# A change to a kernel

A Trainium2 kernel in Tile. Each change is traced through the code before it is run; then its result is given, and at the end why.

## The inputs

From the reference program:

~~~python
D_MODEL = 1024
BATCH = 1
SEQ = 1024
DEPTH = 1
CHUNK = 64
EPS = 1e-6
GLA_HEADS = 4
GLA_DK = 128
GLA_DV = 128
GLA_LOWRANK = 16
GLA_TAU = 16.0
GLA_QK = GLA_HEADS * GLA_DK
GLA_V = GLA_HEADS * GLA_DV
SGU_GROUPS = 4
SGU_GROUP_DIM = 128
SGU_BLOCK = 128
SGU_W = SGU_GROUPS * SGU_GROUP_DIM
PEER_HEADS = 8
PEER_DKEY = 256
PEER_NKEYS = 128
PEER_TOPK = 16
PEER_EXPERTS = PEER_NKEYS * PEER_NKEYS
PEER_TOKEN_BLOCK = 128
IN_COLS = (GLA_QK, GLA_QK, GLA_V, GLA_V, GLA_LOWRANK, SGU_W, SGU_W, D_MODEL, D_MODEL)
IN_WIDTH = sum(IN_COLS)
kernel_name = "hybrid_gla_sgu_peer_block"
_drawn_inputs = setup_inputs
def setup_inputs(seed: int = 0) -> dict:
    key = jax.random.key(seed)
    ks = jax.random.split(key, 24)
    f32 = jnp.float32
    L, D = DEPTH, D_MODEL
    nrm = lambda k, shape, scale: jax.random.normal(k, shape, f32) * scale
    return {
        "x": jax.random.normal(ks[0], (BATCH, SEQ, D), f32),
        "norm1_g": 1.0 + nrm(ks[1], (L, D), 0.02),
        "w_in": nrm(ks[2], (L, D, IN_WIDTH), D ** -0.5),
        "w_gate_up": nrm(ks[3], (L, GLA_LOWRANK, GLA_QK), GLA_LOWRANK ** -0.5),
        "b_gate": 1.0 + nrm(ks[4], (L, GLA_QK), 0.1),
        "gla_norm_g": 1.0 + nrm(ks[5], (L, GLA_V), 0.02),
        "sgu_ln_g": 1.0 + nrm(ks[6], (L, SGU_W), 0.02),
        "sgu_ln_b": nrm(ks[7], (L, SGU_W), 0.02),
        "sgu_w": nrm(ks[8], (L, SGU_GROUPS, SGU_BLOCK, SGU_BLOCK), 0.5 * SGU_BLOCK ** -0.5),
        "sgu_b": 1.0 + nrm(ks[9], (L, SGU_GROUPS, SGU_BLOCK), 0.02),
        "w_branch_a": nrm(ks[10], (L, GLA_V, D), GLA_V ** -0.5),
        "w_branch_b": nrm(ks[11], (L, SGU_W, D), SGU_W ** -0.5),
        "w_out": nrm(ks[12], (L, D, D), D ** -0.5),
        "norm2_g": 1.0 + nrm(ks[13], (L, D), 0.02),
        "peer_wq": nrm(ks[14], (L, D, PEER_HEADS * PEER_DKEY), D ** -0.5),
        "peer_k1": nrm(ks[15], (L, PEER_NKEYS, PEER_DKEY // 2), (PEER_DKEY // 2) ** -0.5),
        "peer_k2": nrm(ks[16], (L, PEER_NKEYS, PEER_DKEY // 2), (PEER_DKEY // 2) ** -0.5),
        "peer_u": nrm(ks[17], (L, PEER_EXPERTS, D), D ** -0.5),
        "peer_v": nrm(ks[18], (L, PEER_EXPERTS, D), PEER_HEADS ** -0.5),
        "final_g": 1.0 + nrm(ks[19], (D,), 0.02),
    }
def setup_inputs(seed=0):
    import zlib
    import numpy as np
    out = dict(_drawn_inputs(seed))
    spreads = {}
    factors = {'gla_norm_g': 64.664,
     'sgu_ln_g': 140.776,
     'sgu_ln_b': 138.804,
     'sgu_b': 65.345,
     'final_g': 22.737,
     'norm2_g': 20.09}
    for name, (base, spread) in spreads.items():
        noise = np.random.default_rng([zlib.crc32(name.encode()), seed]).standard_normal(out[name].shape)
        drawn = base * np.exp(spread * noise) if base else spread * noise
        out[name] = __import__('jax').numpy.asarray(drawn.astype(out[name].dtype))
    for name, factor in factors.items():
        out[name] = (out[name] * factor).astype(out[name].dtype)
    return out
~~~

## The kernel

This version passes the check below. Parts that the changes do not touch are left out, as marked.

~~~python
from contextlib import ExitStack
import concourse.bass as bass
import concourse.tile as tile
from concourse.ap import dram_disjoint_views
from concourse import mybir
from concourse.masks import make_identity
from concourse._compat import with_exitstack
F32 = mybir.dt.float32
F32R = mybir.dt.float32r
BF16 = mybir.dt.bfloat16
I32 = mybir.dt.int32
U32 = mybir.dt.uint32
# ... lines 13 to 17 left out
PSUM = bass.MemoryType.PSUM
DRAM = bass.MemoryType.DRAM
P = 128
T = 1024
D = 1024
DC = D // P
NBLK = T // P
EPS = 1e-6
HEADS = 8
TOPK = 16
HK = HEADS * TOPK
NEG = -3.0e38
GROUPS = ("ddd", "ddg", "gg")
HEAD = 24
GI = 3
# ... lines 33 to 38 left out
NCAND = sum(na * nb for _, na, nb in RECTS)
CH_SV, CH_K, CH_V, CH_R, CH_SU, CH_Q, CH_GA, CH_GB = 0, 4, 8, 12, 16, 20, 24, 32
@with_exitstack
def block_kernel(ctx: ExitStack, tc: tile.TileContext, a, out):
    nc = tc.nc
    kinds = "".join(GROUPS)
    DB = [b for b in range(NBLK) if kinds[b] == "d"]
    GB = [b for b in range(NBLK) if kinds[b] == "g"]
    NB = len(DB)
    TB = NB * P
    const = ctx.enter_context(tc.tile_pool(name="const", bufs=1))
    keep = ctx.enter_context(tc.tile_pool(name="keep", bufs=1))
# ... lines 51 to 59 stand in the diff
    eps_t = const.tile([P, 1], F32, name="eps_t")
    nc.vector.memset(eps_t, EPS)
    iota_f = const.tile([P, P], F32, name="iota_f")
    nc.gpsimd.iota(iota_f, pattern=[[1, P]], base=0, channel_multiplier=0,
                   allow_small_or_imprecise_dtypes=True)
    h_d = [dram.tile([P, D], F32, name=f"h_d{b}") for b in range(NBLK)]
    n2_d = [dram.tile([P, D], F32, name=f"n2_d{b}") for b in range(NBLK)]
    s_d = [dram.tile([P, 2 * HEADS, P], F32, name=f"s_d{b}") for b in range(NBLK)]
    idx_f, gate = {}, {}
    for b in range(NBLK):
        idx_f[b] = (fr if b in DB else keep).tile([P, HK], F32, name=f"idx_f{b}")
        gate[b] = keep.tile([P, HK], F32, name=f"gate{b}")
    g_d = {b: dram.tile([P * P, P], F32, name=f"g_d{b}") for b in DB}
# ... lines 73 to 79 stand in the diff
    S = {"state": state0}
    def mm_ps(name):
# ... lines 82 to 88 stand in the diff
        nc.vector.tensor_scalar(v, ss, scale, EPS, op0=ALU.mult, op1=ALU.add)
        s = pool.tile([P, n], F32, name=name + "s", tag=name + "s", bufs=2)
        nc.scalar.activation(s, v, AF.Sqrt)
        r = pool.tile([P, n], F32, name=name + "r", tag=name + "r", bufs=2)
        nc.vector.reciprocal(r, s)
        q = pool.tile([P, n], F32, name=name + "q", tag=name + "q", bufs=2)
        nc.vector.tensor_tensor(q, r, r, op=ALU.mult)
        nc.vector.tensor_tensor(q, q, v, op=ALU.mult)
# ... lines 97 to 105 stand in the diff
        for c0 in range(0, nch, 4):
            ps = sm_ps("tp")
            for c in range(4):
                nc.tensor.transpose(ps[:, c * P:(c + 1) * P], src[:, (c0 + c) * P:(c0 + c + 1) * P], ident)
# ... lines 110 to 122 stand in the diff
    nc.gpsimd.iota(dif, pattern=[[-1, P]], base=0, channel_multiplier=1,
                   allow_small_or_imprecise_dtypes=True)
    nc.vector.tensor_scalar(mask, dif, 0.0, None, op0=ALU.is_gt)
    nc.vector.memset(mask[64:128, 0:64], 0.0)
    ind = fr.tile([P, 2], F32, name="ind")
# ... lines 128 to 374 stand in the diff
        nc.vector.max_index(ix[:, 0:8], v[:, 0:8], s)
        s2 = tk.tile([P, P], F32, name="s2")
        nc.vector.match_replace(out=s2[:, :n], in_to_replace=v[:, 0:8], in_values=s, imm_value=NEG)
        nc.vector.max(v[:, 8:16], s2[:, :n])
        nc.vector.max_index(ix[:, 8:16], v[:, 8:16], s2[:, :n])
    def topk_steps(b):
        vals = tk.tile([P, HK], F32, name="vals")
        for h in range(HEADS):
            s = tk.tile([P, 2, P], F32, name="s")
            nc.sync.dma_start(s, s_d[b][:, 2 * h:2 * h + 2, :])
            v = tk.tile([P, 2, TOPK], F32, name="v")
            ix = tk.tile([P, 2, TOPK], U32, name="ix")
            for half in range(2):
                top16(v[:, half, :], ix[:, half, :], s[:, half, :])
            x = tk.tile([P, 2, TOPK], F32, name="xf")
            nc.vector.tensor_scalar(x[:, 0, :], ix[:, 0, :], 128.0, None, op0=ALU.mult)
# ... lines 391 to 407 left out
            for k in range(TOPK):
                junk = tk.tile([P, NCAND], F32, name="junk")
                nc.vector.scalar_tensor_tensor(
                    junk, iota_f[:, :NCAND], pf[:, k:k + 1], ci, op0=ALU.is_equal,
                    op1=ALU.mult, accum_out=idx_f[b][:, h * TOPK + k:h * TOPK + k + 1])
            yield 2.5
        g = gate[b].rearrange("p (h k) -> p h k", h=HEADS)
        vb = vals.rearrange("p (h k) -> p h k", h=HEADS)
        nc.vector.tensor_tensor(g, vb, vb[:, :, 0:1].to_broadcast([P, HEADS, TOPK]), op=ALU.subtract)
        nc.scalar.activation(gate[b], gate[b], AF.Exp)
        sm = tk.tile([P, HEADS], F32, name="sm")
        nc.vector.tensor_reduce(sm, g, axis=AX.X, op=ALU.add)
        rc = tk.tile([P, HEADS], F32, name="rc")
        nc.vector.reciprocal(rc, sm)
        nc.vector.tensor_tensor(g, g, rc.unsqueeze(2).to_broadcast([P, HEADS, TOPK]), op=ALU.mult)
        yield 1.0
    def zero_fill():
        for b in DB:
# ... lines 426 to 433 stand in the diff
        before = []
        for h in range(HEADS):
            adds = []
            for k in range(TOPK):
                c = h * TOPK + k
                add = nc.gpsimd.indirect_dma_start(out=g_v[b][k].rearrange("e (t o) -> (e t) o", o=1),
                                                   out_offset=bass.IndirectOffsetOnAxis(ap=sx[:, c:c + 1], axis=0),
                                                   in_=gate[b][:, c:c + 1], in_offset=None, compute_op=ALU.add).ins
                if k == 0:
                    for x in before:
                        tc.add_manual_dep(add, x.name, SYNC, reason="adds of the head before")
                else:
                    tc.add_manual_dep(add, adds[0].name, NOSYNC, reason="behind the first add of the head")
                adds.append(add)
            before = adds
            yield 16.8
    def finish(pool, b, acc, fg):
        o = pool.tile([P, D], F32, name="fo", tag="fo", bufs=2)
        rms_rows(pool, acc, fg, o, "rf")
        nc.sync.dma_start(out[b * P:(b + 1) * P, :], o)
    last = {}
    def paced(ins):
        if "act" in last:
            tc.add_manual_dep(ins.ins, last["act"].name, SYNC, reason="pace")
    def queued(ins, engine):
        if engine in last:
            tc.add_manual_dep(ins.ins, last[engine].name, NOSYNC, reason="pace")
    def gather_steps(gat):
# ... lines 462 to 465 left out
        def u_steps(b):
            ii = gat.tile([P, HK], I32, name="ii", bufs=2)
            nc.vector.tensor_copy(ii, idx_f[b])
            n2 = gat.tile([P, D], F32, name="gn2")
# ... lines 470 to 472 left out
            def dot():
                u, k = us.pop(0)
                queued(nc.vector.scalar_tensor_tensor(u, u, 1.0, n2, op0=ALU.mult, op1=ALU.mult,
                                                      accum_out=hv[:, k:k + 1]), "dve")
            for k in range(HK):
                u = gat.tile([P, D], F32, name="gu", bufs=3)
                paced(nc.gpsimd.indirect_dma_start(out=u, out_offset=None, in_=a["pu"],
                                                   in_offset=bass.IndirectOffsetOnAxis(ap=ii[:, k:k + 1], axis=0)))
                us.append((u, k))
# ... lines 482 to 486 left out
            w = gat.tile([P, HK], F32, name="w")
            nc.scalar.activation(w, hv, AF.Gelu_apprx_tanh)
            nc.vector.tensor_tensor(w, w, gate[b], op=ALU.mult)
            tp = sm_ps("wtp")
            nc.tensor.transpose(tp[:, 0:P], idx_f[b], ident)
            nc.tensor.transpose(tp[:, P:2 * P], w, ident)
            iT = gat.tile([P, P], I32, name="iT", bufs=2)
            nc.scalar.activation(iT, tp[:, 0:P], AF.Copy)
            wT = gat.tile([P, 32, 4], F32, name="wT", bufs=2)
            nc.scalar.activation(wT.rearrange("p t g -> p g t"), tp[:, P:2 * P].rearrange("p (g t) -> p g t", g=4),
                                 AF.Copy)
            ws[b] = (iT, wT)
# ... lines 499 to 505 stand in the diff
                for dh in range(2):
                    for g in range(4):
                        queued(nc.tensor.matmul(acc[32 * g:32 * g + 32, dh, :], z[:, g, 31 - r:63 - r],
                                                vs[g][:, dh * 512:(dh + 1) * 512], start=r == 0, stop=r == 31,
                                                tile_position=(0, 32 * g)), "pe")
            prev = None
            for r in range(32):
                vs = []
                for g in range(4):
                    v = gat.tile([P, D], F32, name="gv", bufs=GVB)
# ... lines 516 to 518 left out
                    vs.append(v)
                    yield 1.46
                if prev is not None:
# ... lines 522 to 525 left out
            res = gat.tile([P, D], F32, name="gres", tag="gu", bufs=3)
            nc.sync.dma_start(res, h_d[b])
            nc.vector.tensor_tensor(res, res, acc.rearrange("p a d -> p (a d)"), op=ALU.add)
# ... lines 529 to 534 left out
        for b in GB:
            its = [v_steps(b)] + ([tu_steps(b + 1)] if b + 1 in GB else [])
# ... lines 537 to 557 left out
    def pump(us):
        for q in queues:
            q.run(us)
    def drain():
        while any(q.its for q in queues):
            pump(10.0)
    def dense(pump, q_scat):
        TP = TB // 2 if TB > 512 else TB
        NP = TB // TP
        with tc.tile_pool(name="dn", bufs=1) as dn:
            nh = dn.tile([P, DC, TB], F32R, name="dnh")
            nl = dn.tile([P, DC, TB], F32R, name="dnl")
            acc = [dn.tile([P, D], F32, name=f"dacc{b}") for b in range(NB)]
            for bb in range(NB):
                n2 = dn.tile([P, D], F32, name="dn2", tag="raw", bufs=3)
                nc.sync.dma_start(n2, n2_d[DB[bb]])
                bl = slice(bb * P, (bb + 1) * P)
                transpose_split(n2, nh[:, :, bl], nl[:, :, bl], DC)
                nc.sync.dma_start(acc[bb], h_d[DB[bb]])
            def split(dst, src):
                raw = dn.tile([P, D], F32, name="raw", tag="raw", bufs=3)
                nc.sync.dma_start(raw, src)
                hi = dn.tile([P, D], F32R, name=dst + "h", tag=dst + "h", bufs=2 if dst == "u" else GI)
                lo = dn.tile([P, D], F32R, name=dst + "l", tag=dst + "l", bufs=2 if dst == "u" else GI)
# ... lines 582 to 600 left out
            def gated(i, A):
                G = dn.tile([P, NB, P], F32, name="G", bufs=2)
# ... lines 603 to 610 left out
            def v_phase(group):
                for b in range(NB):
                    bl = slice(b * P, (b + 1) * P)
# ... lines 614 to 626 left out
            while q_scat.its:
                q_scat.run(10.0)
            prev, cur = None, []
            for i in range(P):
# ... lines 631 to 636 left out
                if not cur and prev is not None:
                    v_phase(prev)
                vh, vl = split("v", a["pv"][i * P:(i + 1) * P, :])
                cur.append((ah, al, vh, vl))
# ... lines 641 to 643 left out
            for b in range(NB):
                nc.sync.dma_start(h_d[DB[b]], acc[b])
    def topk_then_scatter(bs):
        for b in bs:
# ... lines 648 to 665 stand in the diff
        drain()
    with tc.tile_pool(name="fin", bufs=2) as fin:
        fg = bcast_row(fin, a["gf"], D, "fg")
        for b in DB + GB:
            x = fin.tile([P, D], F32, name="fx")
            nc.sync.dma_start(x, h_d[b])
            finish(fin, b, x, fg)
def layouts(i):
# ... lines 674 to 676 left out
    def chunks(w):
        n = w.shape[1] // P
        return c(w.reshape(DC, P, n, P).transpose(2, 1, 0, 3))
    r = {k: np.asarray(v) for k, v in i.items()}
    w = r["w_in"][0]
    q, k, v, rr, al, su, sv, ga, gb = np.split(w, np.cumsum([512, 512, 512, 512, 16, 512, 512, 1024])[:8], axis=1)
    wt = chunks(np.concatenate([sv, k, v, rr, su, q, ga, gb], axis=1))
    wab = np.concatenate([r["w_branch_a"][0], r["w_branch_b"][0]], axis=0)
# ... lines 685 to 719 left out
~~~

## The check

Each version is built for the chip and then run in the instruction-level simulator with its race detector on. The run must end, and the outputs must be finite and agree with the reference within bounds. A version can fail by a data race, a semaphore race, a deadlock, NaN or inf, wrong values, a read of memory that it has not written, or a refusal by the build. The simulator fills memory that was never written with NaN and refuses most reads of bytes that still belong to an earlier tile. Tile gives a tile its slot at its first write; tiles of one tag take their slots in the order in which the code first writes them, while other ready work may be reordered; a deadlock over slots is found when the kernel is built. The race detector takes semaphore waits and drains, with what follows from them, as order. Queue order serves between TensorE's matmuls and transposes, except in the row-tile case below; on another engine it does not order a compute instruction's write after an earlier compute instruction's read, whatever the distance. It also counts as data races, when nothing orders them, two engines on one PSUM bank and 32-partition quadrant, reads included; two matmuls from different row tiles of one tiling mode into one bank and quadrant; and two Pool instructions in which different Q7 cores both read or both write the same 16 partitions, the cores being counted from each operand's start partition. A wait on an engine's compute instruction covers its earlier compute instructions. Most reads of SBUF or PSUM bytes last written under another tensor's name are refused, padding included.

## Change 1, to the kernel above

~~~diff
--- before.py
+++ after.py
@@ -51,9 +51,8 @@
     tk = ctx.enter_context(tc.tile_pool(name="tk", bufs=1))
     dram = ctx.enter_context(tc.tile_pool(name="dram", bufs=1, space=DRAM))
     pmm = ctx.enter_context(tc.tile_pool(name="pmm", bufs=4, space=PSUM))
-    psm = ctx.enter_context(tc.tile_pool(name="psm", bufs=2, space=PSUM))
-    pgv = ctx.enter_context(tc.tile_pool(name="pgv", bufs=1, space=PSUM))
     fx0 = ctx.enter_context(ExitStack())
+    pools = {"sm": fx0.enter_context(tc.tile_pool(name="psm", bufs=4, space=PSUM))}
     fr = fx0.enter_context(tc.tile_pool(name="fr", bufs=1))
     ident = const.tile([P, P], F32, name="ident")
     make_identity(nc, ident)
@@ -73,7 +72,8 @@
     g_v = {b: dram_disjoint_views(g_d[b], TOPK) for b in DB}
     col = const.tile([P, 1], F32, name="col")
     nc.gpsimd.iota(col, pattern=[[0, 1]], base=0, channel_multiplier=1, allow_small_or_imprecise_dtypes=True)
-    zero = fr.tile([P, D], F32, name="zero")
+    ZW = 256
+    zero = fr.tile([P, ZW], F32, name="zero")
     nc.vector.memset(zero, 0.0)
     state0 = fr.tile([P, 4, P], F32, name="state", tag="state", bufs=2)
     nc.vector.memset(state0, 0.0)
@@ -82,7 +82,7 @@
         t = pmm.tile([P, 512], F32, name=name, tag="mm")
         return t
     def sm_ps(name):
-        t = psm.tile([P, 512], F32, name=name, tag="sm")
+        t = pools["sm"].tile([P, 512], F32, name=name, tag="sm")
         return t
     def rstd_of(pool, ss, scale, n, name):
         v = pool.tile([P, n], F32, name=name + "v", tag=name + "v", bufs=2)
@@ -97,9 +97,9 @@
         nc.vector.tensor_scalar(q, q, -0.5, 1.5, op0=ALU.mult, op1=ALU.add)
         nc.vector.tensor_tensor(r, r, q, op=ALU.mult)
         return r
-    def rms_rows(pool, x, g, o, name):
+    def rms_rows(pool, x, g, o, name, junk=None):
         ss = pool.tile([P, 1], F32, name=name + "ss", tag=name + "ss", bufs=2)
-        nc.scalar.activation(o, x, AF.Square, accum_out=ss)
+        nc.scalar.activation(o if junk is None else junk, x, AF.Square, accum_out=ss)
         r = rstd_of(pool, ss, 1.0 / D, 1, name)
         nc.vector.scalar_tensor_tensor(o, x, r, g, op0=ALU.mult, op1=ALU.mult)
     def transpose_split(src, hi, lo, nch):
@@ -110,13 +110,10 @@
             pv = ps.rearrange("p (c t) -> p c t", c=4)
             nc.scalar.activation(hi[:, c0:c0 + 4, :], pv, AF.Copy)
             nc.vector.tensor_tensor(lo[:, c0:c0 + 4, :], pv, hi[:, c0:c0 + 4, :].bitcast(F32), op=ALU.subtract)
-    def bcast_row(pool, src, n, name, tag=None):
-        t = pool.tile([P, n], F32, name=name, tag=tag or name)
-        nc.sync.dma_start(t, src.to_broadcast([P, n]))
-        return t
     kT = const.tile([P, 2, P], F32, name="kT")
     nc.sync.dma_start(kT, a["kT"])
-    wga = fr.tile([17, 512], F32, name="wga")
+    wgb = fr.tile([33, 512], F32, name="wgb")
+    wga = wgb[0:17, :]
     nc.sync.dma_start(wga, a["w_ga"])
     mask = fr.tile([P, P], F32, name="mask")
     dif = fr.tile([P, P], F32, name="dif")
@@ -128,247 +125,286 @@
     nc.vector.memset(ind, 0.0)
     nc.vector.memset(ind[0:64, 0:1], 1.0)
     nc.vector.memset(ind[64:128, 1:2], 1.0)
-    def front(g0, nb, pump):
-        TG = nb * P
-        with ExitStack() as fx:
-            fp = fx.enter_context(tc.tile_pool(name=f"fp{g0}", bufs=1))
-            wp = fx.enter_context(tc.tile_pool(name=f"wp{g0}", bufs=2))
-            wk = fx.enter_context(tc.tile_pool(name=f"wk{g0}", bufs=2))
-            def load_w(src, c0, n):
-                hi = wp.tile([P, DC, n * P], F32R, name="whi", tag="whi")
-                lo = wp.tile([P, DC, n * P], F32R, name="wlo", tag="wlo")
-                for j in range(n):
-                    raw = wp.tile([P, DC, P], F32, name="wraw", tag="wraw", bufs=2)
-                    nc.sync.dma_start(raw, src[c0 + j])
+    def bcast_row(pool, src, n, name, tag=None):
+        t = pool.tile([P, n], F32, name=name, tag=tag or name)
+        nc.sync.dma_start(t, src.to_broadcast([P, n]))
+        return t
+    wal = fr.tile([P, DC, 16], F32, name="wal")
+    nc.sync.dma_start(wal, a["walr"])
+    bs = wgb[32:33, :]
+    nc.sync.dma_start(bs, a["sgu_b"])
+    wsp = fr.tile([P, 4, P], F32, name="wsp")
+    nc.sync.dma_start(wsp, a["sgu_wT"])
+    nc.vector.memset(wsp[64:128, :, 0:64], 0.0)
+    ones = fr.tile([33, P], F32, name="ones")
+    nc.vector.memset(ones, 1.0)
+    ones1 = ones[32:33, :]
+    lng = bcast_row(fr, a["ln_g"], 512, "lng")
+    lnb = bcast_row(fr, a["ln_b"], 512, "lnb")
+    gout = bcast_row(fr, a["gla_g"], 512, "gout")
+    nc.vector.tensor_scalar(gout, gout, 0.5, None, op0=ALU.mult)
+    def front_all(groups, pump, after_first, after_group):
+        TGM = max(len(g) for g in groups) * P
+        fx = ExitStack()
+        fp = fx.enter_context(tc.tile_pool(name="fp", bufs=1))
+        wp = fx.enter_context(tc.tile_pool(name="wp", bufs=2))
+        wk = fx.enter_context(tc.tile_pool(name="wk", bufs=2))
+        def load_w(src, c0, n):
+            hi = wp.tile([P, DC, n * P], F32R, name="whi", tag="whi")
+            lo = wp.tile([P, DC, n * P], F32R, name="wlo", tag="wlo")
+            for j in range(n):
+                raw = wp.tile([P, DC, P], F32, name="wraw", tag="wraw", bufs=2)
+                nc.sync.dma_start(raw, src[c0 + j])
+                sl = slice(j * P, (j + 1) * P)
+                nc.scalar.activation(hi[:, :, sl], raw, AF.Copy)
+                nc.vector.tensor_tensor(lo[:, :, sl], raw, hi[:, :, sl].bitcast(F32), op=ALU.subtract)
+            return hi, lo
+        def mm3(ps, lh, ll, rh, rl, n, first=True, last=True):
+            for c in range(n):
+                nc.tensor.matmul(ps, lh(c), rh(c), start=first and c == 0, stop=False)
+                nc.tensor.matmul(ps, lh(c), rl(c), start=False, stop=False)
+                nc.tensor.matmul(ps, ll(c), rh(c), start=False, stop=last and c == n - 1)
+        def pair(name, tag, n, TG, bufs=1):
+            hi = fp.tile([P, n, TGM], F32R, name=name + "h", tag=tag + "h", bufs=bufs)
+            lo = fp.tile([P, n, TGM], F32R, name=name + "l", tag=tag + "l", bufs=bufs)
+            return hi[:, :, :TG], lo[:, :, :TG]
+        def proj_nat(G, src, c0, evac, m):
+            mh, ml = m
+            for half in range(2):
+                hi, lo = load_w(src, c0 + 2 * half, 2)
+                for b in range(G["nb"]):
+                    bl = slice(b * P, (b + 1) * P)
+                    ps = mm_ps("pn")
+                    mm3(ps[:, :256], lambda c: mh[:, c, bl], lambda c: ml[:, c, bl],
+                        lambda c: hi[:, c, :], lambda c: lo[:, c, :], DC)
+                    evac(b, slice(half * 256, (half + 1) * 256), ps[:, :256])
+        def proj_tr(G, src, c0, n, evac, m):
+            mh, ml = m
+            TG = G["TG"]
+            for c2 in range(0, n, 2):
+                hi, lo = load_w(src, c0 + c2, 2)
+                for j in range(2):
                     sl = slice(j * P, (j + 1) * P)
-                    nc.scalar.activation(hi[:, :, sl], raw, AF.Copy)
-                    nc.vector.tensor_tensor(lo[:, :, sl], raw, hi[:, :, sl].bitcast(F32), op=ALU.subtract)
-                return hi, lo
-            def mm3(ps, lh, ll, rh, rl, n, first=True, last=True):
-                for c in range(n):
-                    nc.tensor.matmul(ps, lh(c), rh(c), start=first and c == 0, stop=False)
-                    nc.tensor.matmul(ps, lh(c), rl(c), start=False, stop=False)
-                    nc.tensor.matmul(ps, ll(c), rh(c), start=False, stop=last and c == n - 1)
-            g1 = bcast_row(fp, a["g1"], D, "g1", tag="grow")
-            nh = fp.tile([P, DC, TG], F32R, name="nh", tag="nh")
-            nl = fp.tile([P, DC, TG], F32R, name="nl", tag="nl")
-            for b in range(nb):
-                xr = wk.tile([P, D], F32, name="xr", tag="row", bufs=3)
-                nc.sync.dma_start(xr, a["x"][(g0 + b) * P:(g0 + b + 1) * P, :])
-                n1 = wk.tile([P, D], F32, name="n1", tag="row", bufs=3)
+                    ps = mm_ps("pt")
+                    mm3(ps[:, :TG], lambda c: hi[:, c, sl], lambda c: lo[:, c, sl],
+                        lambda c: mh[:, c, :], lambda c: ml[:, c, :], DC)
+                    evac(c2 + j, ps[:, :TG])
+        def w5(name):
+            t = wk.tile([P, 512], F32, name=name, tag="w5", bufs=4)
+            return t
+        def row(name):
+            t = wk.tile([P, D], F32, name=name, tag="row", bufs=3)
+            return t
+        def per_block(G, name, tag):
+            return [fp.tile([P, 512], F32, name=name, tag=f"{tag}{b}") for b in range(G["nb"])]
+        def start_group(G):
+            G["n1"] = pair("n1", "n", DC, G["TG"], 2)
+            g1 = bcast_row(fp, a["g1"], D, "g1", "grow")
+            for b in range(G["nb"]):
+                t0 = (G["g0"] + b) * P
+                xr = row("xr")
+                nc.sync.dma_start(xr, a["x"][t0:t0 + P, :])
+                n1 = row("n1")
                 rms_rows(wk, xr, g1, n1, "r1")
                 bl = slice(b * P, (b + 1) * P)
-                transpose_split(n1, nh[:, :, bl], nl[:, :, bl], DC)
-            def proj_nat(c0, evac):
-                for half in range(2):
-                    hi, lo = load_w(a["wt"], c0 + 2 * half, 2)
-                    for b in range(nb):
-                        bl = slice(b * P, (b + 1) * P)
-                        ps = mm_ps("pn")
-                        mm3(ps[:, :256], lambda c: nh[:, c, bl], lambda c: nl[:, c, bl],
-                            lambda c: hi[:, c, :], lambda c: lo[:, c, :], DC)
-                        evac(b, half, ps[:, :256])
-            def proj_tr(src, c0, n, evac, mh=None, ml=None):
-                mh, ml = (nh, nl) if mh is None else (mh, ml)
-                for c2 in range(0, n, 2):
-                    hi, lo = load_w(src, c0 + c2, 2)
-                    for j in range(2):
-                        sl = slice(j * P, (j + 1) * P)
-                        ps = mm_ps("pt")
-                        mm3(ps[:, :TG], lambda c: hi[:, c, sl], lambda c: lo[:, c, sl],
-                            lambda c: mh[:, c, :], lambda c: ml[:, c, :], DC)
-                        evac(c2 + j, ps[:, :TG])
-            ybh = fp.tile([P, 4, TG], F32R, name="ybh", tag="ya")
-            ybl = fp.tile([P, 4, TG], F32R, name="ybl", tag="yb")
-            yah = fp.tile([P, 4, TG], F32R, name="yah", tag="yc")
-            yal = fp.tile([P, 4, TG], F32R, name="yal", tag="yd")
-            with tc.tile_pool(name=f"sg{g0}", bufs=1) as sg:
-                bs = sg.tile([1, 512], F32, name="bs")
-                nc.sync.dma_start(bs, a["sgu_b"])
-                wsp = sg.tile([P, 4, P], F32, name="wsp")
-                nc.sync.dma_start(wsp, a["sgu_wT"])
-                nc.vector.memset(wsp[64:128, :, 0:64], 0.0)
-                ones1 = sg.tile([1, P], F32, name="ones1")
-                nc.vector.memset(ones1, 1.0)
-                lng = bcast_row(sg, a["ln_g"], 512, "lng")
-                lnb = bcast_row(sg, a["ln_b"], 512, "lnb")
-                sv = [sg.tile([P, 512], F32, name=f"sv{b}") for b in range(nb)]
-                proj_nat(CH_SV, lambda b, half, ps: nc.scalar.activation(
-                    sv[b][:, half * 256:(half + 1) * 256], ps, AF.Gelu_apprx_tanh))
-                su = sg.tile([P, 4, TG], F32, name="su")
-                proj_tr(a["wt"], CH_SU, 4, lambda c, ps: nc.scalar.activation(
-                    su[:, c, :], ps, AF.Gelu_apprx_tanh))
-                for b in range(nb):
-                    st = wk.tile([P, 6], F32, name="st", tag="st")
-                    nc.vector.bn_stats(st, sv[b])
-                    mv = wk.tile([P, 2], F32, name="mv", tag="mv")
-                    nc.vector.bn_aggr(mv, st)
-                    r = rstd_of(wk, mv[:, 1:2], 1.0, 1, "rv")
-                    vn = wk.tile([P, 512], F32, name="vn", tag="w5", bufs=3)
-                    nc.vector.tensor_scalar(vn, sv[b], mv[:, 0:1], r, op0=ALU.subtract, op1=ALU.mult)
-                    nc.vector.tensor_tensor(vn, vn, lng, op=ALU.mult)
-                    nc.vector.tensor_tensor(vn, vn, lnb, op=ALU.add)
-                    ps = sm_ps("mix")
-                    nc.tensor.matmul(ps, ones1, bs, start=True, stop=False)
-                    for g in range(4):
-                        nc.tensor.matmul(ps[:, g * P:(g + 1) * P], vn[:, g * P:(g + 1) * P], wsp[:, g, :],
-                                         start=False, stop=g == 3)
-                    bl = slice(b * P, (b + 1) * P)
-                    yb = wk.tile([P, 4, P], F32, name="yb", tag="w5", bufs=3)
-                    nc.vector.tensor_tensor(yb, ps.rearrange("p (g t) -> p g t", g=4), su[:, :, bl], op=ALU.mult)
-                    nc.scalar.activation(ybh[:, :, bl], yb, AF.Copy)
-                    nc.vector.tensor_tensor(ybl[:, :, bl], yb, ybh[:, :, bl].bitcast(F32), op=ALU.subtract)
-                    pump(6)
-            with tc.tile_pool(name=f"gl{g0}", bufs=1) as gl:
-                gout = bcast_row(gl, a["gla_g"], 512, "gout")
-                nc.vector.tensor_scalar(gout, gout, 0.5, None, op0=ALU.mult)
-                alr = gl.tile([17, TG], F32, name="alr")
-                nc.vector.memset(alr, 1.0)
-                wal = gl.tile([P, DC, 16], F32, name="wal")
-                nc.sync.dma_start(wal, a["walr"])
-                wah = wp.tile([P, DC, P], F32R, name="wah", tag="whi")
-                wall = wp.tile([P, DC, P], F32R, name="wall", tag="wlo")
-                nc.scalar.activation(wah, nh[:, :, 0:P].bitcast(F32), AF.Copy, scale=0.0)
-                nc.scalar.activation(wall, nh[:, :, 0:P].bitcast(F32), AF.Copy, scale=0.0)
-                nc.scalar.activation(wah[:, :, 0:16], wal, AF.Copy)
-                nc.vector.tensor_tensor(wall[:, :, 0:16], wal, wah[:, :, 0:16].bitcast(F32), op=ALU.subtract)
-                ps = mm_ps("pa")
-                mm3(ps[:, :TG], lambda c: wah[:, c, :], lambda c: wall[:, c, :],
-                    lambda c: nh[:, c, :], lambda c: nl[:, c, :], DC)
-                nc.scalar.activation(alr[0:16, :], ps[0:16, :TG], AF.Copy)
-                qT = gl.tile([P, 4, TG], F32, name="qT")
-                proj_tr(a["wt"], CH_Q, 4, lambda c, ps: nc.scalar.activation(
-                    qT[:, c, :], ps, AF.Copy, scale=float(P) ** -0.5))
-                kn = [gl.tile([P, 512], F32, name=f"kn{b}") for b in range(nb)]
-                vv = [gl.tile([P, 512], F32, name=f"vv{b}") for b in range(nb)]
-                rs = [gl.tile([P, 512], F32, name=f"rs{b}") for b in range(nb)]
-                proj_nat(CH_K, lambda b, half, ps: nc.scalar.activation(
-                    kn[b][:, half * 256:(half + 1) * 256], ps, AF.Copy))
-                proj_nat(CH_V, lambda b, half, ps: nc.scalar.activation(
-                    vv[b][:, half * 256:(half + 1) * 256], ps, AF.Copy))
-                def r_evac(b, half, ps):
-                    sl = slice(half * 256, (half + 1) * 256)
-                    th = wk.tile([P, 256], F32, name="th", tag="th")
-                    nc.scalar.activation(th, ps, AF.Tanh, scale=0.5)
-                    nc.vector.scalar_tensor_tensor(rs[b][:, sl], th, 1.0, ps, op0=ALU.add, op1=ALU.mult)
-                    nc.vector.tensor_tensor(rs[b][:, sl], rs[b][:, sl], gout[:, sl], op=ALU.mult)
-                proj_nat(CH_R, r_evac)
-                for b in range(nb):
-                    bl = slice(b * P, (b + 1) * P)
-                    zp = sm_ps("zp")
-                    nc.tensor.matmul(zp, alr[:, bl], wga, start=True, stop=True)
-                    la = wk.tile([P, 512], F32, name="la", tag="w5", bufs=3)
-                    nc.scalar.activation(la, zp, AF.Abs)
-                    nc.scalar.activation(la, la, AF.Exp, scale=-1.0)
-                    nc.scalar.activation(la, la, AF.Ln, bias=1.0)
-                    nc.vector.scalar_tensor_tensor(la, zp, 0.0, la, op0=ALU.min, op1=ALU.subtract)
-                    sp = sm_ps("sp")
-                    nc.tensor.matmul(sp, mask, la, start=True, stop=True)
-                    kd = wk.tile([P, 512], F32, name="kd", tag="w5", bufs=3)
-                    nc.scalar.activation(kd, sp, AF.Exp, scale=1.0 / 16.0)
-                    nc.vector.tensor_tensor(kd, kd, kn[b], op=ALU.mult)
-                    tp = sm_ps("tot")
-                    for h in range(4):
-                        nc.tensor.matmul(tp[:, h * 2:h * 2 + 2], la[:, h * P:(h + 1) * P], ind,
-                                         start=True, stop=True)
-                    dec = wk.tile([P, 8], F32, name="dec", tag="dec")
-                    nc.scalar.activation(dec, tp[:, 0:8], AF.Exp, scale=1.0 / 16.0)
-                    op = sm_ps("op")
-                    for ch in range(2):
-                        c64 = slice(ch * 64, ch * 64 + 64)
-                        kv = sm_ps("kv")
-                        for h in range(4):
-                            nc.tensor.matmul(kv[:, h * P:(h + 1) * P], kd[c64, h * P:(h + 1) * P],
-                                             vv[b][c64, h * P:(h + 1) * P], start=True, stop=True)
-                        new = fr.tile([P, 4, P], F32, name="state", tag="state", bufs=2)
-                        for h in range(4):
-                            nc.vector.scalar_tensor_tensor(new[:, h, :], S["state"][:, h, :],
-                                                           dec[:, h * 2 + ch:h * 2 + ch + 1],
-                                                           kv[:, h * P:(h + 1) * P], op0=ALU.mult, op1=ALU.add)
-                        S["state"] = new
-                        for h in range(4):
-                            nc.tensor.matmul(op[c64, h * P:(h + 1) * P],
-                                             qT[:, h, b * P + ch * 64:b * P + ch * 64 + 64], new[:, h, :],
-                                             start=True, stop=True)
-                    ss = wk.tile([P, 4], F32, name="oss", tag="oss")
-                    ya = wk.tile([P, 512], F32, name="ya", tag="w5", bufs=3)
-                    for h in range(4):
-                        nc.scalar.activation(ya[:, h * P:(h + 1) * P], op[:, h * P:(h + 1) * P], AF.Square,
-                                             accum_out=ss[:, h:h + 1])
-                    r = rstd_of(wk, ss, 1.0 / P, 4, "ro")
-                    for h in range(4):
-                        hs = slice(h * P, (h + 1) * P)
-                        nc.vector.scalar_tensor_tensor(ya[:, hs], op[:, hs], r[:, h:h + 1], rs[b][:, hs],
-                                                       op0=ALU.mult, op1=ALU.mult)
-                    transpose_split(ya, yah[:, :, bl], yal[:, :, bl], 4)
-                    pump(6)
-            with tc.tile_pool(name=f"mg{g0}", bufs=1) as mg:
-                mh = mg.tile([P, DC, TG], F32R, name="mh")
-                ml = mg.tile([P, DC, TG], F32R, name="ml")
-                for c2 in range(0, DC, 2):
-                    tgs = {}
-                    for br, base in ((0, CH_GA), (1, CH_GB)):
-                        wh, wl = load_w(a["wt"], base + c2, 2)
-                        for j in range(2):
-                            sl = slice(j * P, (j + 1) * P)
-                            pg = mm_ps("pg")
-                            mm3(pg[:, :TG], lambda c: wh[:, c, sl], lambda c: wl[:, c, sl],
-                                lambda c: nh[:, c, :], lambda c: nl[:, c, :], DC)
-                            tg = wk.tile([P, TG], F32, name="tg", tag="tg", bufs=5)
-                            nc.scalar.activation(tg, pg[:, :TG], AF.Tanh, scale=0.5)
-                            tgs[br, j] = tg
-                    wh, wl = load_w(a["wab"], c2, 2)
-                    for j in range(2):
-                        sl = slice(j * P, (j + 1) * P)
-                        for br, yh, yl in ((0, yah, yal), (1, ybh, ybl)):
-                            pb = mm_ps("pb")
-                            mm3(pb[:, :TG], lambda c: wh[:, br * 4 + c, sl], lambda c: wl[:, br * 4 + c, sl],
-                                lambda c: yh[:, c, :], lambda c: yl[:, c, :], 4)
-                            tg = tgs[br, j]
-                            nc.vector.scalar_tensor_tensor(tg, tg, 1.0, pb[:, :TG], op0=ALU.add, op1=ALU.mult)
-                        u0, u1 = tgs[0, j], tgs[1, j]
-                        nc.vector.tensor_tensor(u0, u0, u1, op=ALU.add)
-                        nc.scalar.activation(mh[:, c2 + j, :], u0, AF.Copy)
-                        nc.vector.tensor_tensor(ml[:, c2 + j, :], u0, mh[:, c2 + j, :].bitcast(F32),
-                                                op=ALU.subtract)
-                    pump(6)
-                ht = [fp.tile([P, D], F32, name=f"ht{b}", tag="y" + "abc"[b]) for b in range(nb)]
-                for b in range(nb):
-                    nc.sync.dma_start(ht[b], a["x"][(g0 + b) * P:(g0 + b + 1) * P, :])
-                for q4 in range(4):
-                    hi, lo = load_w(a["wo"], 2 * q4, 2)
-                    sl = slice(q4 * 256, (q4 + 1) * 256)
-                    for b in range(nb):
-                        bl = slice(b * P, (b + 1) * P)
-                        ps = mm_ps("po")
-                        mm3(ps[:, :256], lambda c: mh[:, c, bl], lambda c: ml[:, c, bl],
-                            lambda c: hi[:, c, :], lambda c: lo[:, c, :], DC)
-                        nc.vector.scalar_tensor_tensor(ht[b][:, sl], ps[:, :256], 0.5, ht[b][:, sl],
-                                                       op0=ALU.mult, op1=ALU.add)
-                g2 = bcast_row(fp, a["g2"], D, "g2", tag="grow")
-                n2h = fp.tile([P, DC, TG], F32R, name="n2h", tag="nh")
-                n2l = fp.tile([P, DC, TG], F32R, name="n2l", tag="nl")
-                for b in range(nb):
-                    bl = slice(b * P, (b + 1) * P)
-                    nc.sync.dma_start(h_d[g0 + b], ht[b])
-                    n2 = wk.tile([P, D], F32, name="n2", tag="row", bufs=3)
-                    rms_rows(wk, ht[b], g2, n2, "r2")
-                    nc.sync.dma_start(n2_d[g0 + b], n2)
-                    transpose_split(n2, n2h[:, :, bl], n2l[:, :, bl], DC)
+                transpose_split(n1, G["n1"][0][:, :, bl], G["n1"][1][:, :, bl], DC)
+            G["sv"] = per_block(G, "sv", "s")
+            proj_nat(G, a["wt"], CH_SV, lambda b, sl, ps: nc.scalar.activation(
+                G["sv"][b][:, sl], ps, AF.Gelu_apprx_tanh), G["n1"])
+        def sgu_block(G, b):
+            sv, su, (ybh, ybl) = G["sv"][b], G["su"], G["yb"]
+            st = wk.tile([P, 6], F32, name="st", tag="st")
+            nc.vector.bn_stats(st, sv)
+            mv = wk.tile([P, 2], F32, name="mv", tag="mv")
+            nc.vector.bn_aggr(mv, st)
+            r = rstd_of(wk, mv[:, 1:2], 1.0, 1, "rv")
+            vn = w5("vn")
+            nc.vector.tensor_scalar(vn, sv, mv[:, 0:1], r, op0=ALU.subtract, op1=ALU.mult)
+            nc.vector.tensor_tensor(vn, vn, lng, op=ALU.mult)
+            nc.vector.tensor_tensor(vn, vn, lnb, op=ALU.add)
+            ps = sm_ps("mix")
+            nc.tensor.matmul(ps, ones1, bs, start=True, stop=False)
+            for g in range(4):
+                nc.tensor.matmul(ps[:, g * P:(g + 1) * P], vn[:, g * P:(g + 1) * P], wsp[:, g, :],
+                                 start=False, stop=g == 3)
+            bl = slice(b * P, (b + 1) * P)
+            t = w5("yb")
+            yb = t.rearrange("p (g t) -> p g t", g=4)
+            nc.vector.tensor_tensor(yb, ps.rearrange("p (g t) -> p g t", g=4), su[:, :, bl], op=ALU.mult)
+            nc.scalar.activation(ybh[:, :, bl], yb, AF.Copy)
+            nc.vector.tensor_tensor(ybl[:, :, bl], yb, ybh[:, :, bl].bitcast(F32), op=ALU.subtract)
+        def decay_block(G, b):
+            bl = slice(b * P, (b + 1) * P)
+            zp = sm_ps("zp")
+            nc.tensor.matmul(zp, G["alr"][:, bl], wga, start=True, stop=True)
+            la = w5("la")
+            nc.scalar.activation(la, zp, AF.Abs)
+            nc.scalar.activation(la, la, AF.Exp, scale=-1.0)
+            nc.scalar.activation(la, la, AF.Ln, bias=1.0)
+            nc.vector.scalar_tensor_tensor(la, zp, 0.0, la, op0=ALU.min, op1=ALU.subtract)
+            sp = sm_ps("sp")
+            nc.tensor.matmul(sp, mask, la, start=True, stop=True)
+            nc.scalar.activation(G["kd"][b], sp, AF.Exp, scale=1.0 / 16.0)
+            tp = sm_ps("tot")
+            for h in range(4):
+                nc.tensor.matmul(tp[:, h * 2:h * 2 + 2], la[:, h * P:(h + 1) * P], ind, start=True, stop=True)
+            dec = fp.tile([P, 8], F32, name="dec", tag=f"dec{b}")
+            nc.scalar.activation(dec, tp[:, 0:8], AF.Exp, scale=1.0 / 16.0)
+            G["dec"].append(dec)
+        def state_block(G, b):
+            kd, vv, dec = G["kd"][b], G["vv"][b], G["dec"][b]
+            op = sm_ps("op")
+            for ch in range(2):
+                c64 = slice(ch * 64, ch * 64 + 64)
+                kv = sm_ps("kv")
+                for h in range(4):
+                    nc.tensor.matmul(kv[:, h * P:(h + 1) * P], kd[c64, h * P:(h + 1) * P],
+                                     vv[c64, h * P:(h + 1) * P], start=True, stop=True)
+                new = fr.tile([P, 4, P], F32, name="state", tag="state", bufs=2)
+                for h in range(4):
+                    nc.vector.scalar_tensor_tensor(new[:, h, :], S["state"][:, h, :],
+                                                   dec[:, h * 2 + ch:h * 2 + ch + 1],
+                                                   kv[:, h * P:(h + 1) * P], op0=ALU.mult, op1=ALU.add)
+                S["state"] = new
+                for h in range(4):
+                    nc.tensor.matmul(op[c64, h * P:(h + 1) * P],
+                                     G["qT"][:, h, b * P + ch * 64:b * P + ch * 64 + 64], new[:, h, :],
+                                     start=True, stop=True)
+            ss = wk.tile([P, 4], F32, name="oss", tag="oss")
+            on = vv
+            for h in range(4):
+                nc.scalar.activation(on[:, h * P:(h + 1) * P], op[:, h * P:(h + 1) * P], AF.Square,
+                                     accum_out=ss[:, h:h + 1])
+            r = rstd_of(wk, ss, 1.0 / P, 4, "ro")
+            for h in range(4):
+                hs = slice(h * P, (h + 1) * P)
+                nc.scalar.activation(on[:, hs], op[:, hs], AF.Copy, scale=r[:, h:h + 1])
+        def branches(G):
+            TG, nb, n1 = G["TG"], G["nb"], G["n1"]
+            su = fp.tile([P, 4, TGM], F32, name="su", tag="q")
+            G["su"] = su[:, :, :TG]
+            proj_tr(G, a["wt"], CH_SU, 4, lambda c, ps: nc.scalar.activation(
+                G["su"][:, c, :], ps, AF.Gelu_apprx_tanh), n1)
+            alr = fp.tile([17, TGM], F32, name="alr")
+            nc.vector.memset(alr, 1.0)
+            wah = wp.tile([P, DC, P], F32R, name="wah", tag="whi")
+            wall = wp.tile([P, DC, P], F32R, name="wall", tag="wlo")
+            nc.scalar.activation(wah, n1[0][:, :, 0:P].bitcast(F32), AF.Copy, scale=0.0)
+            nc.scalar.activation(wall, n1[0][:, :, 0:P].bitcast(F32), AF.Copy, scale=0.0)
+            nc.scalar.activation(wah[:, :, 0:16], wal, AF.Copy)
+            nc.vector.tensor_tensor(wall[:, :, 0:16], wal, wah[:, :, 0:16].bitcast(F32), op=ALU.subtract)
+            ps = mm_ps("pa")
+            mm3(ps[:, :TG], lambda c: wah[:, c, :], lambda c: wall[:, c, :],
+                lambda c: n1[0][:, c, :], lambda c: n1[1][:, c, :], DC)
+            nc.scalar.activation(alr[0:16, :TG], ps[0:16, :TG], AF.Copy)
+            G["alr"], G["dec"] = alr, []
+            G["kd"] = per_block(G, "kd", "kd")
+            G["yb"] = pair("yb", "yb", 4, TG)
+            for b in range(nb):
+                decay_block(G, b)
+                sgu_block(G, b)
+                pump(3)
+            G["vv"] = per_block(G, "vv", "vv")
+            proj_nat(G, a["wt"], CH_V, lambda b, sl, ps: nc.scalar.activation(G["vv"][b][:, sl], ps, AF.Copy), n1)
+            proj_nat(G, a["wt"], CH_K, lambda b, sl, ps: nc.vector.tensor_tensor(
+                G["kd"][b][:, sl], G["kd"][b][:, sl], ps, op=ALU.mult), n1)
+            qT = fp.tile([P, 4, TGM], F32, name="qT", tag="q")
+            G["qT"] = qT
+            proj_tr(G, a["wt"], CH_Q, 4, lambda c, ps: nc.scalar.activation(
+                qT[:, c, :TG], ps, AF.Copy, scale=float(P) ** -0.5), n1)
+            for b in range(nb):
+                state_block(G, b)
+                pump(3)
+            G["rs"] = per_block(G, "rs", "s")
+            def r_evac(b, sl, ps):
+                th = wk.tile([P, 256], F32, name="th", tag="th")
+                nc.scalar.activation(th, ps, AF.Tanh, scale=0.5)
+                rs = G["rs"][b][:, sl]
+                nc.vector.scalar_tensor_tensor(rs, th, 1.0, ps, op0=ALU.add, op1=ALU.mult)
+                nc.vector.tensor_tensor(rs, rs, gout[:, sl], op=ALU.mult)
+            proj_nat(G, a["wt"], CH_R, r_evac, n1)
+            G["ya"] = pair("ya", "ya", 4, TG)
+            for b in range(nb):
+                bl = slice(b * P, (b + 1) * P)
+                nc.vector.tensor_tensor(G["vv"][b], G["vv"][b], G["rs"][b], op=ALU.mult)
+                transpose_split(G["vv"][b], G["ya"][0][:, :, bl], G["ya"][1][:, :, bl], 4)
+                pump(3)
+        def merge(G):
+            TG, nb, n1 = G["TG"], G["nb"], G["n1"]
+            (yah, yal), (ybh, ybl) = G["ya"], G["yb"]
+            mh, ml = pair("m", "n", DC, TG, 2)
+            for c2 in range(0, DC, 2):
+                tgs = {}
+                for br, base in ((0, CH_GA), (1, CH_GB)):
+                    def g_evac(j, ps):
+                        tg = wk.tile([P, TGM], F32, name="tg", tag="tg", bufs=6)
+                        nc.scalar.activation(tg[:, :TG], ps, AF.Tanh, scale=0.5)
+                        tgs[br, j] = tg[:, :TG]
+                    proj_tr(G, a["wt"], base + c2, 2, g_evac, n1)
+                wh, wl = load_w(a["wab"], c2, 2)
+                for j in range(2):
+                    sl = slice(j * P, (j + 1) * P)
+                    for br, yh, yl in ((0, yah, yal), (1, ybh, ybl)):
+                        pb = mm_ps("pb")
+                        mm3(pb[:, :TG], lambda c: wh[:, br * 4 + c, sl], lambda c: wl[:, br * 4 + c, sl],
+                            lambda c: yh[:, c, :], lambda c: yl[:, c, :], 4)
+                        tg = tgs[br, j]
+                        nc.vector.scalar_tensor_tensor(tg, tg, 1.0, pb[:, :TG], op0=ALU.add, op1=ALU.mult)
+                    u0, u1 = tgs[0, j], tgs[1, j]
+                    nc.vector.tensor_tensor(u0, u0, u1, op=ALU.add)
+                    nc.scalar.activation(mh[:, c2 + j, :], u0, AF.Copy)
+                    nc.vector.tensor_tensor(ml[:, c2 + j, :], u0, mh[:, c2 + j, :].bitcast(F32),
+                                            op=ALU.subtract)
+                    pump(9)
+            ht = [fp.tile([P, D], F32, name="ht", tag=("yah", "yal", "ybh")[b]) for b in range(nb)]
+            for b in range(nb):
+                t0 = (G["g0"] + b) * P
+                nc.sync.dma_start(ht[b], a["x"][t0:t0 + P, :])
+            for q2 in range(2):
+                def o_evac(b, sl, ps):
+                    hs = ht[b][:, q2 * 512 + sl.start:q2 * 512 + sl.stop]
+                    nc.vector.scalar_tensor_tensor(hs, ps, 0.5, hs, op0=ALU.mult, op1=ALU.add)
+                proj_nat(G, a["wo"], 4 * q2, o_evac, (mh, ml))
+                pump(9)
+            g2 = bcast_row(fp, a["g2"], D, "g2", "grow")
+            G["n2"] = pair("n2", "n", DC, TG, 2)
+            for b in range(nb):
+                nc.sync.dma_start(h_d[G["g0"] + b], ht[b])
+                rms_rows(wk, ht[b], g2, ht[b], "r2", row("sq"))
+                nc.sync.dma_start(n2_d[G["g0"] + b], ht[b])
+                bl = slice(b * P, (b + 1) * P)
+                transpose_split(ht[b], G["n2"][0][:, :, bl], G["n2"][1][:, :, bl], DC)
+        def queries(G):
+            TG, nb = G["TG"], G["nb"]
             def q_evac(c, ps):
                 h, half = divmod(c, 2)
-                qp = wk.tile([P, TG], F32, name="qp", tag="tg", bufs=5)
-                nc.scalar.activation(qp, ps, AF.Copy)
+                qp = wk.tile([P, TGM], F32, name="qp", tag="tg", bufs=6)
+                nc.scalar.activation(qp[:, :TG], ps, AF.Copy)
                 sps = sm_ps("sps")
                 for b in range(nb):
                     nc.tensor.matmul(sps[:, b * P:(b + 1) * P], qp[:, b * P:(b + 1) * P], kT[:, half, :],
                                      start=True, stop=True)
-                sc = wk.tile([P, nb, P], F32, name="sc", tag="tg", bufs=5)
-                nc.scalar.activation(sc, sps[:, :TG].rearrange("p (b k) -> p b k", b=nb), AF.Copy)
+                sc = wk.tile([P, TGM], F32, name="sc", tag="tg", bufs=6)
+                nc.scalar.activation(sc[:, :TG], sps[:, :TG], AF.Copy)
                 for b in range(nb):
-                    nc.sync.dma_start(s_d[g0 + b][:, c, :], sc[:, b, :])
+                    nc.sync.dma_start(s_d[G["g0"] + b][:, c, :], sc[:, b * P:(b + 1) * P])
                 pump(3)
-            proj_tr(a["wq"], 0, 2 * HEADS, q_evac, n2h, n2l)
+            proj_tr(G, a["wq"], 0, 2 * HEADS, q_evac, G["n2"])
+        Gs, g0 = [], 0
+        for ks in groups:
+            Gs.append({"g0": g0, "nb": len(ks), "TG": len(ks) * P})
+            g0 += len(ks)
+        start_group(Gs[0])
+        for n, G in enumerate(Gs):
+            branches(G)
+            merge(G)
+            if n == 0:
+                after_first()
+            if n + 1 < len(Gs):
+                start_group(Gs[n + 1])
+            queries(G)
+            after_group(G)
+        return fx
     def top16(v, ix, s):
         n = s.shape[-1]
         nc.vector.max(v[:, 0:8], s)
@@ -426,8 +462,8 @@
             gv = g_d[b].rearrange("(p r) t -> p (r t)", p=P)
             for q in range(4):
                 n = P * P // 4
-                nc.sync.dma_start(gv[:, q * n:(q + 1) * n].rearrange("p (r e) -> p r e", e=D),
-                                  zero.unsqueeze(1).to_broadcast([P, n // D, D]))
+                nc.sync.dma_start(gv[:, q * n:(q + 1) * n].rearrange("p (r e) -> p r e", e=ZW),
+                                  zero.unsqueeze(1).to_broadcast([P, n // ZW, ZW]))
     def scatter_steps(b):
         sx = keep.tile([P, HK], I32, name="sx", tag="sx", bufs=NB)
         nc.vector.tensor_scalar(sx, idx_f[b], float(P), col, op0=ALU.mult, op1=ALU.add)
@@ -499,7 +535,7 @@
             yield 0
         def v_steps(b):
             iT, wT = ws[b]
-            acc = pgv.tile([P, 2, 512], F32, name="gacc")
+            acc = pools["gv"].tile([P, 2, 512], F32, name="gacc")
             def products(r, vs):
                 z = wz[r % 2]
                 nc.scalar.activation(z[:, :, 31:32], wT[:, r, :].unsqueeze(2), AF.Copy)
@@ -648,18 +684,17 @@
             yield from topk_steps(b)
             q_scat.its.append(scatter_steps(b))
     q_topk, q_scat, q_gat = Queue(RATE_TOPK), Queue(RATE_SCAT, turns=True), Queue(RATE_GATHER)
-    g0 = 0
-    for ks in GROUPS:
-        nb = len(ks)
-        front(g0, nb, pump)
-        if g0 == 0:
-            zero_fill()
-        q_topk.its.append(topk_then_scatter([b for b in range(g0, g0 + nb) if b in DB]))
-        g0 += nb
+    def after_group(G):
+        q_topk.its.append(topk_then_scatter([b for b in range(G["g0"], G["g0"] + G["nb"]) if b in DB]))
+    fx = front_all(GROUPS, pump, zero_fill, after_group)
     while q_topk.its:
         pump(10.0)
+    fx.close()
     fx0.close()
-    with tc.tile_pool(name="gat", bufs=1) as gat:
+    with tc.tile_pool(name="gat", bufs=1) as gat, \
+            tc.tile_pool(name="psm2", bufs=2, space=PSUM) as psm, \
+            tc.tile_pool(name="pgv", bufs=1, space=PSUM) as pgv:
+        pools["sm"], pools["gv"] = psm, pgv
         q_gat.its.append(gather_steps(gat))
         dense(pump, q_scat)
         last.clear()
~~~

### Trace

1. Hunks in the diff's order:
   - Pools: `psm` goes from 2 to 4 bufs and into `fx0`. `pgv` is no longer opened at the start.
   - `zero`: shrinks to [P,256].
   - `sm_ps`: reads `pools["sm"]`.
   - `rms_rows`: gets `junk`.
   - Constants: `wga` and `bs` become rows 0:17 and 32:33 of `wgb`. `ones1` becomes row 32 of `ones`. The SGU and GLA constants move to `fr`.
   - `front` becomes `front_all`: tags `nh`/`nl` (2 bufs), `s*`, `q`, `kd*`, `vv*`, `yah`/`yal`/`ybh`/`ybl` and `dec*`, with a new phase order.
   - Zero fill: uses `ZW`.
   - Tail: `psm2` and `pgv` open beside `gat`, and the queue appends go through `after_group`.

2. PSUM. A [P,512] F32 tile is 2048 B, one bank. Front: `pmm` 4 + `psm` 4 = 8. Later: `pmm` 4 + `psm2` 2 + `pgv` 1 x [P,2,512] (2 banks) = 8. Is a pool used while closed? `sm_ps` looks in the dict at call time. The dict is refilled before `dense(pump, q_scat)`, and `v_steps` takes `pools["gv"]` from work drained inside that `with`. The printed top-k and scatter lines take no PSUM. Closing order is `fx.close()` then `fx0.close()`, the reverse of opening. This closes.

3. Zero fill. `n = 4096`, so `n // ZW = 16` and the source is [P,16,256]. The destination is 4096 columns viewed as (16,256). q = 0, 1, 3 cover columns 0..4095, 4096..8191 and 12288..16383 of 16384. `nc.vector.memset(zero, 0.0)` fills all 256 columns. The fill is issued by `after_first()`, before any scatter is queued by `after_group`.

4. `wgb`. The DMAs write rows 0:17 and 32:33. Rows 17..31 are never written: does anything read them? The reads are `wga` (K=17, matching `alr[:, bl]` of 17 rows) and `bs` (K=1). Neither touches them. `ones` is memset on 33 partitions from 0, so `ones[32:33]` is written.

5. `nc.tensor.matmul(ps, ones1, bs, start=True, stop=False)`. Both operands now start at partition 32, so the row tile is (32,0). The Trainium skill's TensorE page asks that the row position match the operands' start at 0/32/64/96, which holds. Is it a race with the `vn` matmuls in that bank? Those have K=128 and use the whole array, which is another tiling mode, so the counted case of two row tiles of one mode does not arise. `zp` (K=17, row tile 0) shares the mode but has its own tile. If its bank is reused, the release through its ScalarE and VectorE readers stands between. The start matmul covers 512 columns x 128 partitions, so bits are cleared once for the bank and the four quarter-width groups add onto the bias.

6. Tag `nh`/`nl`, 2 bufs, first writes in code order: n1_0 (slot 0), m_0 (slot 1), n2_0 (slot 0), n1_1 (slot 1), m_1 (slot 0), n2_1 (slot 1), n1_2, m_2, n2_2. n2_0 waits for n1_0, last read by the `CH_GA`/`CH_GB` projections, which are earlier. n1_1 waits for m_0, last read by the `wo` projection, also earlier. `queries(G0)` reads n2_0 after n1_1 is written, but in the other slot. m_1 waits for those queries, also earlier in code. No wait points forward.

7. Other tags:
   - `s{b}`: sv, then rs (after `sgu_block`), then the next sv (after the multiply by `G["rs"][b]`).
   - `q`: su is last read in `sgu_block`, and qT is written after it.
   - `ht` takes `yah`, `yal`, `ybh` after the last `pb` matmul. It needs 4096 B in a 6144 B slot.
   - `grow`: g1, g2, g1 in turn.
   - `tg` 6: four gates live in `merge`; two per step in `queries`.
   - `w5` 4: la is finished before vn and yb.
   - `sm` 4: op is held while two kv tiles pass.
   
   No deadlock appears.

8. The last group has TG=256 in tiles of 384. `pair` returns `[:, :, :TG]`, and su, alr, tg, qp and sc are sliced to `:TG`. qT is written `:TG` and read up to b=1, column 255. No unwritten columns are read.

9. GLA reordering. `kd` = exp(sp/16) is written whole, then multiplied by each 256-column K result. `nc.vector.tensor_tensor(kd, kd, ps)` has one PSUM input, which is legal. `on = vv`: both kv passes read `vv[c64]` before the Square writes in the code, so the write-after-read is on tracked tiles. Then `on = op*r`, and later `vv*rs`: the same product op*r*rs. The `AF.Copy` with `scale=r[:, h:h+1]` uses a per-partition pointer scale, which the ScalarE page allows. `dec` persists per block in list order b=0,1,2. State order over groups is unchanged, since `branches` runs group by group.

10. `rms_rows(wk, ht[b], g2, ht[b], "r2", row("sq"))`. In place: does Square destroy x? No, it goes to `sq`. The final multiply is elementwise at identical addresses. The `h_d` store reads ht earlier in code, and Tile orders the overwrite after it. The `n2_d` store and the transposes read the new value.

11. `wo`: chunks 4*q2 + 2*half go to columns q2*512 + half*256. For q2=1, half=1: chunk 6, columns 768..1023. This equals the old q4=3. In `merge`, `g_evac` reads `br` while the loop holds it, and `proj_tr` passes j=0,1.

12. SBUF, bytes per partition.
    - `fp`: n 49152, grow 4096, s 6144, q 6144, alr 1536, kd 6144, yb 12288, vv 6144, ya 12288, dec 96 = 104032.
    - `wp`: 16384+16384+8192 = 40960.
    - `wk`: row 12288, w5 8192, tg 9216, th 2048 = 31744, plus small tiles of 336 (up to about 1344 if each takes 32 B).
    - `fr`: zero 1024, state 4096, wgb 2048, mask and dif 1024, ind 8, idx_f 2560, wal 512, wsp 2048, ones 512, lng/lnb/gout 6144 = 19976.
    - `keep`: gates 4096, idx_f 1536, sx 2560 = 8192.
    - `const`, printed: about 2060.
    - `tk`, printed: vals 512, s 1024, v/ix/xf 384, s2 512, sm and rc 64, junk NCAND*4.
    
    Without junk: 104032+40960+32080+19976+8192+2060+2496 = 209796, against 208 KiB = 212992. About 3.2 KB remain for junk, the tiles in the left-out top-k lines and padding. NCAND and those lines are left out, so the total cannot be completed. Candidate lists of 50 to 60 entries would take 200 to 240 B each, which would fit narrowly.

13. `idx_f` for DB blocks lies in `fr`, closed after `while q_topk.its`. Could a scatter first read it later? `scatter_steps` reads `idx_f[b]` in its first lines. `pump` runs every queue in `queues`, and `q_scat` has `turns=True`. The Queue body and rates are left out, so this is not decided. The extra empty generator appended after group 2 still forces at least one pump before the close.

14. Weighing. Data flow, slots, banks, group widths and the row-32 operand all close. The riskiest new access is the K=1 matmul at partition 32, closed by both operands starting there and by the K=128 matmuls being another mode. What remains is the narrow SBUF total, where refusal is possible but not shown, and the `idx_f` question of step 13, which is not decided. The forecast is that the version passes.

Verdict before the run: it passes the check (chance of passing: 77 in 100).

### Result

The version passed the check.

## Why change 1 passed

A near version deadlocked:

~~~text
DeadlockException: Deadlock detected!
Tile alr_9717 (needed by I-9718, InstMemset from kernel.py::289) is waiting for a slot of tag 'alr' (without tag= or offset=, a tile's tag is its name) of pool 'fp' (bufs=1); all of that tag's slots are held by alr_3934.
Tile xr_2837 (needed by I-2838, InstDMACopy from kernel.py::206) is waiting for a slot of tag 'row' of pool 'wk' (bufs=3); all of that tag's slots are held by n2_2763, n2_2780, n2_2797.
Tile whi_3153 (needed by I-3157, InstActivation from kernel.py::159) is waiting for a slot of tag 'whi' (without tag= or offset=, a tile's tag is its name) of pool 'wp' (bufs=2); all of that tag's slots are held by whi_2933, whi_3021.
[cut]
~~~

From that version to this one:

~~~diff
--- before.py
+++ after.py
@@ -98,7 +98,7 @@
         nc.vector.tensor_tensor(r, r, q, op=ALU.mult)
         return r
-    def rms_rows(pool, x, g, o, name):
+    def rms_rows(pool, x, g, o, name, junk=None):
         ss = pool.tile([P, 1], F32, name=name + "ss", tag=name + "ss", bufs=2)
-        nc.scalar.activation(o, x, AF.Square, accum_out=ss)
+        nc.scalar.activation(o if junk is None else junk, x, AF.Square, accum_out=ss)
         r = rstd_of(pool, ss, 1.0 / D, 1, name)
         nc.vector.scalar_tensor_tensor(o, x, r, g, op0=ALU.mult, op1=ALU.mult)
@@ -367,18 +367,14 @@
                 proj_nat(G, a["wo"], 4 * q2, o_evac, (mh, ml))
                 pump(9)
-            G["n2"] = []
             g2 = bcast_row(fp, a["g2"], D, "g2", "grow")
+            G["n2"] = pair("n2", "n", DC, TG, 2)
             for b in range(nb):
                 nc.sync.dma_start(h_d[G["g0"] + b], ht[b])
-                n2 = row("n2")
-                rms_rows(wk, ht[b], g2, n2, "r2")
-                nc.sync.dma_start(n2_d[G["g0"] + b], n2)
-                G["n2"].append(n2)
+                rms_rows(wk, ht[b], g2, ht[b], "r2", row("sq"))
+                nc.sync.dma_start(n2_d[G["g0"] + b], ht[b])
+                bl = slice(b * P, (b + 1) * P)
+                transpose_split(ht[b], G["n2"][0][:, :, bl], G["n2"][1][:, :, bl], DC)
         def queries(G):
             TG, nb = G["TG"], G["nb"]
-            n2h, n2l = pair("n2", "n", DC, TG, 2)
-            for b in range(nb):
-                bl = slice(b * P, (b + 1) * P)
-                transpose_split(G["n2"][b], n2h[:, :, bl], n2l[:, :, bl], DC)
             def q_evac(c, ps):
                 h, half = divmod(c, 2)
@@ -394,5 +390,5 @@
                     nc.sync.dma_start(s_d[G["g0"] + b][:, c, :], sc[:, b * P:(b + 1) * P])
                 pump(3)
-            proj_tr(G, a["wq"], 0, 2 * HEADS, q_evac, (n2h, n2l))
+            proj_tr(G, a["wq"], 0, 2 * HEADS, q_evac, G["n2"])
         Gs, g0 = [], 0
         for ks in groups:
~~~

The easiest place to break is the hand-over of n2 from `merge(G)` to `queries(G)`, because `start_group(Gs[n + 1])` is coded between them. The near version kept the three n2 tiles of group 0 in tag `row` (bufs=3) and transposed them only in `queries`. The message shows `xr_2837` of the next group waiting on `row`, held by n2_2763, n2_2780 and n2_2797.

Their release needed the transposes of `queries`, which write `tp` tiles of tag `sm`. That tag is shared with the `tp` tiles of the next group's `start_group`, whose first write comes earlier in the code and depends on `xr`. Tiles of one tag are first written in code order, so the wait closes on itself. The message prints the `row` edge; the return edge through `sm` is read from the code.

Here `transpose_split(ht[b], G["n2"][0][:, :, bl], G["n2"][1][:, :, bl], DC)` runs inside `merge`, before `start_group`. The normalised rows stay in `ht[b]`, and `row("sq")` is only a junk output, free once Square has written it. Of what `merge` hands to `queries`, only the n2 pair crosses the boundary: with 2 bufs, n2_0 takes n1_0's slot and n1_1 takes m_0's, both with all readers earlier in the code. The deciding rule is the check's slot order, applied to the code. The near version gave no program, so nothing reached a chip.

The trace in hindsight. The forecast was right. Step 6 decided most of it: the n2 pair is written before n1_1, and no wait points forward. Step 10 established that Square goes to `sq` and that ht is rewritten in place, but drew no slot conclusion. Step 7's "No deadlock appears" never lists tag `row`, the one on which the near version jammed. Step 14 ranks the K=1 matmul at partition 32 as the riskiest access, not this hand-over. The sums recount, 209796 B against about 208 KiB included. The pass settles the build-space doubt of step 12 and, for this run, the `idx_f` doubt of step 13. Both rested on left-out lines: NCAND, the top-k body and Queue.

To carry over. When a loop is software-pipelined so that the next group's start is coded before the last consumer of this group, list every tile held across that call and check that its tag still has a slot for the next group's first writes. If it has none, so that those writes wait for the held tile, check too that its release needs no tile whose turn in its tag comes after those writes.
